# A change to a kernel

A Trainium2 kernel in raw Bass. Each change is traced through the code before it is run; then its result is given, and at the end why.

## The inputs

From the reference program:

~~~python
D_MODEL = 1024
BATCH = 1
SEQ = 1024
DEPTH = 1
DEC_BATCH = 8
DEC_SEQ = 1
PAST_LEN = 8192
PAGE_SIZE = 128
D_MIX = D_MODEL
D_HGRN = D_MIX // 2
D_S5 = D_MIX - D_HGRN
HGRN_HEAD_DIM = 128
HGRN_HEADS = D_HGRN // HGRN_HEAD_DIM
HGRN_CHUNK = 64
S5_GROUP_CH = 16
S5_GROUPS = D_S5 // S5_GROUP_CH
S5_STATE = 64
D_FF = ((8 * D_MODEL // 3 + 127) // 128) * 128
CONV_W = 3
D_IN_PROJ = 4 * D_HGRN + D_S5
ALPHA = (2 * DEPTH) ** 0.25
BETA = (8 * DEPTH) ** -0.25
LN_EPS = 1e-5
RMS_EPS = 1e-6
F_FLOOR = 1e-20
kernel_name = "hymba_hgrn2_s5_convffn_deepnorm_step"
~~~

The reference program's inputs, by name, type and shape:

~~~text
x_prompt: float32 [1, 1024, 1024]
x_sample: float32 [8, 1, 1024]
state_hgrn: float32 [1, 8, 4, 128, 128]
state_s5_re: float32 [1, 8, 32, 64]
state_s5_im: float32 [1, 8, 32, 64]
cache_ffn_conv: float32 [1, 8, 2, 5632]
w_in: float32 [1, 1024, 2560]
hgrn_lb_logits: float32 [1, 512]
hgrn_norm_g: float32 [1, 128]
s5_lambda_re: float32 [1, 32, 64]
s5_lambda_im: float32 [1, 32, 64]
s5_log_dt: float32 [1, 32]
s5_b_re: float32 [1, 32, 64, 16]
s5_b_im: float32 [1, 32, 64, 16]
s5_c_re: float32 [1, 32, 16, 64]
s5_c_im: float32 [1, 32, 16, 64]
s5_d: float32 [1, 512]
w_glu: float32 [1, 512, 512]
w_out: float32 [1, 1024, 1024]
ln1_g: float32 [1, 1024]
ln1_b: float32 [1, 1024]
w_ffn_up: float32 [1, 1024, 5632]
ffn_conv_w: float32 [1, 3, 5632]
ffn_conv_b: float32 [1, 5632]
w_ffn_down: float32 [1, 2816, 1024]
ln2_g: float32 [1, 1024]
ln2_b: float32 [1, 1024]
~~~

## The kernel

This version passes the check below. Parts that the changes do not touch are left out, as marked.

~~~python
import concourse.bass as bass
from concourse import mybir
from contextlib import ExitStack
F32 = mybir.dt.float32
F32R = mybir.dt.float32r
ALU = mybir.AluOpType
ACT = mybir.ActivationFunctionType
P = 128
D = 1024
KD = D // P
TP = 1024
NS = 8
T = TP + NS
NB = 3
CW = T // NB
# ... lines 16 to 31 left out
F_FLOOR = 1e-20
PARTS = [(0, 4), (4, 4), (8, 4), (12, 4), (16, 6)]
NK = max(n for _, n in PARTS[:-1])
QW = T // 4
TWO_PI_1 = 6.28125
TWO_PI_2 = 0.0019350051879882812
TWO_PI_3 = 3.019916050e-07
INV_TWO_PI = 0.15915494309189535
ROUND = 12582912.0
PI_SAFE = 3.1415925
U_N, F_N, GLU_N, OUT_N, FFN_N = 0, 4, 16, 20, 22
Y_GROUPS = [(0, 2, 4), (1, 3, 5), (6,), (7,)]
LEVELS = [1, 2, 4, 8, 16, 32, 64]
LAST = [(m, b) for m in range(2) for b in range(NB)] + [(m, b) for b in range(NB) for m in range(2, KD)]
HELD = 2 * NB
ACT_LEVEL = 6
HB = CH // 2
SB = CH // 4
LAST_BANKS = [3 * m + b for m, b in LAST[:HELD]]
# ... lines 51 to 62 stand in the diff
def unit_of(kind, h):
    return F_N + 3 * h + kind
DIRECT = (14, 15)
def rows_of(n):
    if n < GLU_N:
        return list(range(KD))
    if n < OUT_N:
        return list(range(HEADS))
    return list(range(HEADS, KD)) + list(range(HEADS))
PART = 1.32
Z_AFTER = {1: "z", 2: "zh", 3: "zl"}
LO_BEGIN, LO_END = 11, OUT_N + 2
LO_AFTER = 2
X_BUFS = 6
START = (3, 2)
WARM = 10
S5_STEPS = [("s5_prep",), ("s5_k",), ("s5_w", 0), ("s5_w", 1), ("s5_d", 0), ("s5_d", 1), ("s5_y", 0), ("s5_y", 2)]
S5_SLOTS = [
    ("11", "1", "1", "3", "3", "6 wvl", "1", "1 v"),
# ... lines 82 to 92 left out
def order():
    o, queue = [], []
    def unit(n, parts=None):
        last = len(rows_of(n)) - 1
# ... lines 97 to 110 left out
    def run(step, h):
# ... lines 112 to 120 left out
        elif step in ("a+", "b+"):
            o.append(("hp_a", h + 1, "ab".index(step[0])))
# ... lines 123 to 126 left out
        elif step in ("kt", "kv", "o"):
            o.append((step, h - 1))
        elif step in ("f0", "f1", "f2"):
# ... lines 130 to 144 left out
        elif step[:2] == "ms":
            o.append(("ms", h - 1, int(step[2])))
# ... lines 147 to 165 left out
        elif step in ("zh", "zl"):
# ... lines 167 to 232 left out
def bank_uses():
# ... lines 234 to 236 left out
    for s in ORDER:
# ... lines 238 to 245 left out
        elif s[0] == "ms":
            names.append(s)
        elif s[0] in parts:
            names += [s + (x,) for x in parts[s[0]]]
    return {name: (i % 2, i // 2) for i, name in enumerate(names)}
USES = bank_uses()
AHEAD_BANK = USES[("ms", HEADS - 1, 1)][0]
# ... lines 253 to 267 left out
def stages():
    out = [("up", j) for j in range(PARTS[0][1])]
    for q, (j0, nk) in enumerate(PARTS[1:]):
# ... lines 271 to 273 left out
def slot(j, x):
    return 7 if x == "S4" and j % 2 else COMBOS.index(x)
# ... lines 276 to 281 left out
HI_COUNT = {w: i + 1 for i, w in enumerate(JOBS)}
LO_COUNT = {w: i + 1 for kinds in (("combo",), ("tile", "down", "last")) for i, w in enumerate(w for w in JOBS if w[0] in kinds)}
SUM_COUNT = {("combo", j, x): len(SUMS) * (j - PLAIN) + i + 1 for j in range(PLAIN, JT) for i, x in enumerate(SUMS)}
def group_count(j, name):
    return len(GROUPS) * (j - PLAIN) + [g for g, _ in GROUPS].index(name) + 1
def piece_count(j, name):
    return len(PIECES) * (j - PLAIN) + PIECES.index(name) + 1
def mix_count(j, name):
    return len(MIXES) * (j - PLAIN) + MIXES.index(name) + 1
def part_of(j):
    return max(q for q, (j0, _) in enumerate(PARTS) if j0 <= j)
# ... lines 293 to 311 left out
    before, user = {}, {}
# ... lines 313 to 321 left out
class Lane:
    def __init__(self, eng, own):
        self.eng, self.own, self.count, self.last = eng, own, {}, None
    def __call__(self, ins, event=None, by=1):
        if isinstance(event, tuple):
            ins.then_inc(event[0], by)
            self.last = event
            return event
        sem = self.own if event is None else event
# ... lines 331 to 333 left out
        self.last = (sem, self.count[key])
        return self.last
    def sync(self, token=None):
        token = token or self.last
        if token:
            self.eng.wait_ge(*token)
def layer(nc, xT, w_units, w_v, w_glu, w_out, w_up, w_dn, s5q, s5p, dskip, lbl, normg, lnp, convp, s0, cache_old,
          yT, hp, s5st, cache_new, hs, cache_row0):
    ctx = ExitStack()
    with ctx:
# ... lines 344 to 356 left out
        ones_ln = sb("ones_ln", [P, P])
# ... lines 358 to 360 left out
        psum = ctx.enter_context(nc.psum_tensor("psum", [P, 8, 512], F32))
# ... lines 362 to 419 left out
        R = sb("R", [P, KD, T])
# ... lines 421 to 430 left out
        sqacc = RS[:, 0:2 * CW].rearrange("p (i n) -> p i n", i=2)
# ... lines 432 to 437 left out
        hb = [sb(f"hb{i}", [P, T]) for i in range(2)]
# ... lines 439 to 455 left out
        act_own, dve_own, pool_own = sems("act_own dve_own pool_own")
        small_in, consts, dconsts = sems("small_in consts dconsts")
        xs_in, ks_out = sem("xs_in"), sem("ks_out")
        row_in = [sem(f"row_in{i}") for i in range(KD)]
# ... lines 460 to 481 left out
        racc2, mean2, xc2, sq2, sq_used = sems("racc2 mean2 xc2 sq2 sq_used")
        var2, rstd2, t2, y_ready = sems("var2 rstd2 t2 y_ready")
        y_last = sem("y_last")
        rest_done, t2_pool = sems("rest_done t2_pool")
# ... lines 486 to 496 left out
        def banks(slot):
            return psum[:, 3 * slot:3 * slot + 3, 0:CW]
# ... lines 499 to 521 left out
        def blk(b):
            return slice(CW * b, CW * b + CW)
        def evacuated_last(m, b):
            return last_evac, LAST.index((m, b)) + 1
        def square(n):
            if n >= KD * (NB - 1) + SQ_SLOTS:
                return hb[1][:, blk(n % KD - SQ_SLOTS)]
            return ub[n % SQ_SLOTS // NB][:, blk(n % NB)]
        end_mean = hb[0][:, blk(0)]
        end_square = hb[1][:, blk(END)]
        rstd = psum[:, 7, 0:CW]
# ... lines 533 to 546 left out
        def staged(m):
            return (RS[:, :], ub[0][:, 2:2 + T], ub[1][:, 2:2 + T], hb[1][:, :])[STAGE[m]]
# ... lines 549 to 567 left out
        def t_sums(x):
            return rows(R, *t_place(x))
        def t_low(x):
            return rows(TR, *t_place(x))
        def t_high(x):
            p = int(x[2])
            if x[:2] in ("T3", "T2"):
                return TH[:, 2 * p + ("T3", "T2").index(x[:2]), :, :]
# ... lines 576 to 581 left out
        def a_row(j):
            return RS[:, :] if j == held_row else hb[0][:, :]
# ... lines 584 to 592 left out
        def _(sp):
# ... lines 594 to 597 left out
            def load_x(k):
                if k >= X_BUFS:
                    sp.wait_ge(x_lo, k - X_BUFS + 1)
                sp.dma_start(xb[k % X_BUFS], xT[k]).then_inc(row_in[k], 16)
# ... lines 602 to 636 left out
            for k in range(KD):
                if k == X_BUFS:
                    sp.wait_ge(x_lo, KD)
                sp.dma_start(V[:, k, :], w_v[k]).then_inc(row_in[k], 16)
            sp.dma_start(XS[:, :, :], xT[:, :, TP:T].rearrange("k p n -> p k n")).then_inc(xs_in, 16)
            sp.dma_start(cache_row0, cache_old[:, 1, :]).then_inc(y_out, 16)
            for step in ORDER:
# ... lines 644 to 670 left out
                elif kind == "hp_load":
# ... lines 672 to 675 left out
                    for i, dst in enumerate((FZ, Q)):
# ... lines 677 to 726 left out
                elif kind == "res_load":
# ... lines 728 to 730 left out
                    for m in range(KD):
                        sp.dma_start(R[:, m, :], xT[m]).then_inc(row_in[m], 16)
# ... lines 733 to 785 left out
            for b0, b1 in ((0, 2), (2, NB)):
                sp.wait_ge(x1_hi, KD * b1)
                for m in range(KD):
                    sp.dma_start(rscr[m][:, CW * b0:CW * b1], R[:, m, CW * b0:CW * b1]).then_inc(r_saved[b0 // 2], 16)
            for (kind, j), before, nxt in zip(STAGES[1:], STAGES, STAGES[2:] + [None]):
# ... lines 791 to 823 left out
                else:
# ... lines 825 to 829 left out
                    for m in range(KD):
                        if m >= 4:
                            weights_in(("last", j, m))
                        sp.dma_start(R[:, m, :], rscr[m]).then_inc(row_in[m], 16)
                    store_cache(JT - 1)
            for b in range(NB):
                for n, m in enumerate(range(KD) if b < END else END_ACT + END_DVE):
                    if b == END and m in END_DVE:
                        sp.wait_ge(y_last, END_DVE.index(m) + 1)
                    else:
                        sp.wait_ge(y_ready, KD * b + n + 1)
                    sp.dma_start(yT[m][:, blk(b)], R[:, m, blk(b)]).then_inc(y_out, 16)
# ... lines 842 to 848 left out
        def _(act):
# ... lines 850 to 853 left out
            def split_hi(n, count, slot, width):
# ... lines 855 to 857 left out
                me(act.activation(wh[slot][:, 0:width], raw[slot][:, 0:width], ACT.Copy), hi_done)
            def out_hi(m):
                act.wait_ge(stage_in[m - 2], 16)
                act.wait_ge(*freed(("kv", HEADS - 1, 1)))
                me(act.activation(WOH[m - 2][:, :], WOR[m - 2][:, :], ACT.Copy), wo_hi)
            for k in range(KD):
                act.wait_ge(row_in[k], 16)
                me(act.activation(XH[:, k, :], xb[k % X_BUFS], ACT.Copy), x_hi)
                if k == 0:
                    act.wait_ge(w0_in, 16)
                    me(act.activation(wh[0][:, half_w[0]], raw[0][:, half_w[0]], ACT.Copy), w0_hi)
                if k == 1:
                    act.wait_ge(loaded[0], 16)
                    me(act.activation(wh[0][:, half_w[1]], raw[0][:, half_w[1]], ACT.Copy), hi_done)
# ... lines 872 to 879 left out
            for step in ORDER:
                kind, c = step[0], step[1]
                if kind == "unit":
# ... lines 883 to 886 left out
                    if c < GLU_N:
# ... lines 888 to 899 left out
                        if c < F_N:
                            for b in range(NB):
                                nn = min(CW, TP - b * CW) // L
                                me(act.activation(dst[:, 0:TP].rearrange("p (t n) -> p n t", t=L)[:, 43 * b:43 * b + nn, :],
                                                  psum[:, 3 * s + b, 0:nn * L].rearrange("p (n t) -> p n t", t=L), ACT.Copy))
                            me(act.activation(dst[:, TP:T], psum[:, 3 * s + 2, CW - NS:CW], ACT.Copy), evacuated(c))
# ... lines 906 to 908 left out
                        else:
                            me(act.activation(b3(dst), banks(s), ACT.Copy), evacuated(c))
# ... lines 911 to 922 left out
                elif kind == "zh":
                    act.wait_ge(z_ready, c + 1)
                    me(act.activation(XH[:, HEADS + c, :], zb[c], ACT.Copy), z_hi)
                elif kind == "values":
                    ps, fr = use((kind, c, ""))
                    me(act.activation(V[:, c, :] if c < NC else Vs[:, :], ps if c < NC else ps[:, 0:P], ACT.Copy), fr)
                elif kind == "s5_w":
                    for i in (step[2],):
                        ps, fr = use((kind, c, i))
                        me(act.activation(BT[i][:, :, :], ps.rearrange("p (r n) -> p r n", r=PR), ACT.Copy), fr)
# ... lines 933 to 940 left out
                elif kind == "hp_sig":
# ... lines 942 to 946 left out
                    me(act.activation(K[c % 2][:, :], fz[:, :], ACT.Sigmoid, scale=-1.0))
# ... lines 948 to 953 left out
                elif kind == "s0_scale":
                    act.wait_ge(s0_in, 16 * (c + 1))
                    act.wait_ge(qp_ready, c + 1)
                    for b in range(NS):
                        me(act.activation(S0[:, b, :], S0[:, b, :], ACT.Copy, scale=FZ[c % 2][:, TP + b:TP + b + 1]),
                           sf_ready if b == NS - 1 else None)
                elif kind == "level" and step[2] >= ACT_LEVEL:
# ... lines 961 to 965 left out
                    if l == ACT_LEVEL:
                        act.wait_ge(*freed(("level", c, ACT_LEVEL - 1)))
                        for j in range(CH // SB):
                            k = block_of(j)
                            me(act.activation(sc[k, :, k], DG[k, :, :], ACT.Copy), dg_used if j == CH // SB - 1 else None)
                    x = ps[:, 0:NC * hh].rearrange("p (c x) -> p c x", x=hh)
                    for k in range(0, CH, 2 * hh):
                        me(act.activation(sc[k:k + hh, :, k + hh:k + 2 * hh], x[k:k + hh], ACT.Copy), fr if k + 2 * hh == CH else None)
                elif kind == "kt":
                    if c:
                        act.wait_ge(o_full, NB * c)
                    for b in range(2):
                        ps, fr = use((kind, c, b))
                        me(act.activation(KT[:, 4 * b:4 * b + 4, :], ps.rearrange("p (c n) -> p c n", c=4), ACT.Copy), fr)
                elif kind == "o":
                    if c:
                        act.wait_ge(o_out, 16 * c)
                    for b in range(2):
                        ps, fr = use((kind, c, b))
                        me(act.activation(O[:, 512 * b:512 * b + 512], ps, ACT.Copy), fr)
                    ps, fr = use((kind, c, "s"))
                    me(act.activation(O[:, TP:T], ps[:, 0:NS], ACT.Copy), fr)
                    me.sync()
                    for b in range(NB):
                        me(act.activation(KTQ[:, blk(b)], O[:, blk(b)], ACT.Square), sq_ready)
                    exp_and_ln()
                    held["exp_and_ln"] = True
                elif kind == "ms":
# ... lines 994 to 998 left out
                    me(act.activation(KTQ[:, blk(b)], ps[:, 0:CW], ACT.Ln, bias=eps_rms[:, :]), fr)
                    me.sync()
                    me(act.activation(KTQ[:, blk(b)], KTQ[:, blk(b)], ACT.Exp, scale=-0.5), rms_e)
                elif kind == "gelu":
# ... lines 1003 to 1005 left out
                    me(act.activation(XH[:, c, 0:TP].rearrange("p (n t) -> p n t", t=L), ys[c][:, NS:NS + NL, :], ACT.Copy))
                    me(act.activation(XH[:, c, TP:T], ys[c][:, 0:NS, 0], ACT.Copy), g_hi)
                elif kind == "mix":
                    act.wait_ge(mm_done, OUT_N)
                    if c < HEADS - 1:
                        act.wait_ge(ab_rows_in[c], 16 * (GC + 1))
                        me(act.activation(XH[:, c, :], zb[c], ACT.Copy), m_hi)
                    else:
                        b = step[2]
                        act.wait_ge(o_full, NB * c + b + 1)
                        me(act.activation(XH[:, c, blk(b)], O[:, blk(b)], ACT.Copy), m_hi)
                elif kind == "wv":
                    for k in range(KD):
                        act.wait_ge(row_in[k], 32)
                        me(act.activation(WVH[:, k, :], V[:, k, :], ACT.Copy), wv_hi)
                elif kind == "s5_param":
# ... lines 1022 to 1025 left out
                    me(act.activation(sm[:, 3, :], sm[:, 1, :], ACT.Exp, scale=float(L)))
# ... lines 1027 to 1031 left out
            def hi(w):
# ... lines 1033 to 1052 left out
                act.activation(dst, src, ACT.Copy).then_inc(w_hi, 1)
            def layer_norm1():
# ... lines 1055 to 1057 left out
                for b in range(NB):
                    for m in range(KD):
                        act.wait_ge(xc1, KD * b + m + 1)
                        n = KD * b + m - SQ_SLOTS
                        if n >= 0:
                            act.wait_ge(*square_used(n))
                        me(act.activation(square(KD * b + m), R[:, m, blk(b)], ACT.Square), sq1)
# ... lines 1065 to 1071 left out
                    me(act.activation(hb[0][:, blk(b)], psum[:, 7, 0:CW], ACT.Ln, bias=eps_ln[:, :]))
                    me.sync()
                    me(act.activation(hb[0][:, blk(b)], hb[0][:, blk(b)], ACT.Exp, scale=-0.5), rstd1)
                    for m in range(KD):
                        act.wait_ge(t1, KD * b + m + 1)
                        r = R[:, m, blk(b)]
                        me(act.activation(r, r, ACT.Identity, scale=ln_sb[:, 0, m:m + 1], bias=ln_sb[:, 1, m:m + 1]))
                        me.sync()
                        me(act.activation(XH[:, m, blk(b)], r, ACT.Copy), x1_hi)
            layer_norm1()
            def evacuate_tile(j, s):
# ... lines 1083 to 1092 left out
                act.activation(b3(ub[s][:, 2:2 + T]), banks(s), ACT.Copy).then_inc(u_full, 1)
                act.activation(b3(hb[s][:, :]), banks(s), ACT.Identity, scale=cp[s][:, 2:3], bias=cp[s][:, 3:4]).then_inc(h_full[s], 1)
            def take(j, name, group, s, b, bank):
                act.wait_ge(group_done, group_count(j, group))
                act.wait_ge(conv_done, 2 * (j - 1) + s + 1)
                act.activation(ubq(s, b), psum[:, bank, 0:QW], ACT.Copy).then_inc(piece, 1)
            def tap(j, s):
# ... lines 1100 to 1107 left out
                act.activation(hb[s][:, :], ub[s][:, 2:2 + T], ACT.Identity, scale=cp[s][:, 2:3], bias=cp[s][:, 3:4]).then_inc(h_full[s], 1)
            def silu(j):
                act.wait_ge(conv_done, 2 * j + 2)
                act.activation(hb[1][:, :], hb[1][:, :], ACT.Silu).then_inc(silu_done, 1)
            def gated_hi(j):
# ... lines 1113 to 1116 left out
                act.activation(gated("H", j - PARTS[q][0]), a_row(j), ACT.Copy).then_inc(a_hi, 1)
            def high(x):
                act.wait_ge(t_sum, T_SUMS.index(x) + 1)
                if x[:2] in ("T1", "T4"):
                    act.wait_ge(tile_done, 2 * (PLAIN - 1))
                act.activation(t_high(x), t_sums(x), ACT.Copy).then_inc(t_hi, 1)
            for s in range(2):
                evacuate_tile(0, s)
            for (kind, j), before, nxt in zip(STAGES[1:], STAGES, STAGES[2:] + [None]):
# ... lines 1126 to 1211 left out
                        act.wait_ge(*stored_down(before[1], 7))
                    tap(j, 1)
                elif kind == "down":
                    silu(before[1])
                    for m in range(4, KD):
                        hi(("down", j, m))
                    for w in todo:
                        hi(w)
                else:
                    act.wait_ge(group_done, group_count(JT - 1, GROUPS[-1][0]))
                    gated_hi(held_row)
                    for m in range(2, KD):
                        if m == 4:
                            silu(JT - 1)
                            gated_hi(JT - 1)
                        act.wait_ge(*in_raw(LOAD["last", j, m]))
                        n = PARTS[j][1] * P
                        act.activation(XH[:, m, 0:n], raw[m % 2][:, 0:n], ACT.Copy).then_inc(w_hi, 1)
            exp_and_ln()
# ... lines 1231 to 1248 stand in the diff
                me.sync()
                me(act.activation(rstd, hb[0][:, blk(b)], ACT.Exp, scale=-0.5), rstd2)
                if b == END:
                    me(act.activation(hb[0][:, blk(b)], hb[0][:, blk(b)], ACT.Exp, scale=-0.5), rstd2)
            def affine(b, m):
                me(act.activation(R[:, m, blk(b)], R[:, m, blk(b)], ACT.Identity,
                                  scale=ln_sb[:, 2, m:m + 1], bias=ln_sb[:, 3, m:m + 1]), y_ready)
            squares(0)
            inverse(0)
            for m in range(KD):
# ... lines 1259 to 1271 stand in the diff
                    act.wait_ge(t2_pool, END_POOL.index(m) + 1)
                else:
                    act.wait_ge(t2, 2 * KD + m - len(END_POOL) + 1)
                affine(END, m)
        @block.gpsimd
        def _(pool):
            me = Lane(pool, pool_own)
            def split_lo(n, slot, width):
                pool.wait_ge(hi_done, n + 1)
                me(pool.tensor_tensor(wl[slot][:, 0:width], raw[slot][:, 0:width], wh[slot][:, 0:width].bitcast(F32), ALU.subtract), lo_done)
            me(pool.memset(ident[:, :], 0.0))
            me.sync()
            me(pool.affine_select(out=ident[:, :], in_=ident[:, :], compare_op=ALU.not_equal, fill=1.0, base=0,
                                  pattern=[[-1, P]], channel_multiplier=1))
            me(pool.memset(U[:, :, :], 0.0))
            me(pool.memset(TM[:, :, :], 0.0))
            me(pool.memset(H5[0][:, :, :], 0.0))
            me(pool.memset(H5[1][:, :, :], 0.0))
# ... lines 1290 to 1293 left out
            for l, hh in enumerate(LEVELS[:ACT_LEVEL - 1]):
# ... lines 1295 to 1316 left out
            def add_squares_x1(b, m):
# ... lines 1318 to 1321 left out
                pool.tensor_tensor(a, square(KD * b) if m == 1 else a, square(KD * b + m), ALU.add).then_inc(sq1_low, 1)
            for b in range(NB):
                acc = hb[1][:, blk(b)]
                top = KD - 1 if b < NB - 1 else KD - 2
                for m in range(1, top + 1):
# ... lines 1327 to 1332 left out
                    summed = me(pool.tensor_tensor(acc, R[:, 0, blk(b)] if m == 1 else acc, R[:, m, blk(b)], ALU.add),
# ... lines 1334 to 1348 left out
                    n = PARTS[j][1] * P
                    dst, high = (XL[:, x, 0:n], XH[:, x, 0:n]) if kind == "last" and x >= 2 else (wl[x % 4][:, 0:n], wh[x % 4][:, 0:n])
                    src = raw[x % 2][:, 0:n]
                pool.tensor_tensor(dst, src, high.bitcast(F32), ALU.subtract).then_inc(w_lo, 1)
            for w in JOBS:
                if w[0] != "combo":
                    if w == ("tile", 1, 1):
                        pool.wait_ge(x1_lo, KD * NB)
                    elif w == ("last", len(PARTS) - 1, 3):
                        pool.wait_ge(a_lo, JT)
                    lo(w)
            def add_squares(b, m):
                pool.wait_ge(sq2, KD * b + m + 1)
                a = sqacc[:, 0, :]
                if m == 1 and b:
                    pool.wait_ge(var2, b)
                pool.tensor_tensor(a, square(KD * b) if m == 1 else a, square(KD * b + m), ALU.add).then_inc(sq_used, 1)
                pool.wait_ge(sq_used, 4 * b + m)
# ... lines 1367 to 1372 stand in the diff
                        me.sync(summed)
                    summed = me(pool.tensor_tensor(acc, R[:, 0, blk(b)] if m == 1 else acc, R[:, m, blk(b)], ALU.add),
                                racc2 if m == top else None)
                    if b and m == 3 - b:
                        for k in range(1, 5):
                            add_squares(b - 1, k)
                        pool.wait_ge(sq_high, 2 * (NB + b))
                        pool.tensor_tensor(sqacc[:, 0, :], sqacc[:, 0, :], sqacc[:, 1, :], ALU.add).then_inc(sq2_all, 1)
            pool.wait_ge(var2, END)
            a = sqacc[:, 0, :]
            for i in range(1, END_SUMMED):
                pool.wait_ge(sq2, KD * END + i + 1)
                if i > 1:
# ... lines 1386 to 1395 stand in the diff
                me.sync(off[m])
                pool.tensor_tensor(R[:, m, blk(END)], R[:, m, blk(END)], hb[0][:, blk(END)], ALU.mult).then_inc(t2_pool, 1)
        @block.tensor
        def _(pe):
            def product(slot, k, xh, xl, b, first, last):
                w_h, w_l = wh[slot][:, k * P:(k + 1) * P], wl[slot][:, k * P:(k + 1) * P]
                for p_, (w, x) in enumerate(((w_h, xh), (w_h, xl), (w_l, xh))):
                    ins = nc.tensor.matmul(psum[:, 3 * slot + b, 0:CW], w, x[:, k, blk(b)],
                                           start=(first and p_ == 0), stop=(last and p_ == 2))
                return ins
            def products(slot, k, xh, xl, first, last, needs=((), (), ())):
                w_h, w_l = wh[slot][:, k * P:(k + 1) * P], wl[slot][:, k * P:(k + 1) * P]
                for p_, (w, x) in enumerate(((w_h, xh), (w_h, xl), (w_l, xh))):
                    for event in needs[p_]:
                        pe.wait_ge(*event)
                    for b in range(NB):
                        ins = nc.tensor.matmul(psum[:, 3 * slot + b, 0:CW], w, x[:, k, CW * b:CW * b + CW],
                                               start=(first and p_ == 0), stop=(last and p_ == 2))
# ... lines 1414 to 1422 left out
            def out_rows(i, rows):
                m, b = OUTS[i]
                for k in rows:
                    w_h, w_l = (w[m - 2][:, k * P:(k + 1) * P] for w in (WOH, WOL))
                    for p_, (w, x) in enumerate(((w_h, XH), (w_h, XL), (w_l, XH))):
                        last = nc.tensor.matmul(psum[:, out_bank(i), 0:CW], w, x[:, k, blk(b)],
# ... lines 1429 to 1434 left out
            for i in range(WARM):
                nc.tensor.matmul(psum[:, 5, 0:P], ones_rms[:, :], ones_ln[:, :], start=True, stop=True)
            for step in ORDER:
# ... lines 1438 to 1464 left out
                elif kind == "ahead":
                    pe.wait_ge(*freed(("ms", HEADS - 1, 1)))
                    pe.wait_ge(wo_lo, 1)
                    out_rows(0, AHEAD)
                elif kind == "values":
# ... lines 1470 to 1473 left out
                    for k in range(KD):
                        if c == NC:
                            pe.wait_ge(row_in[k], 32)
# ... lines 1477 to 1481 left out
                        for p_, (x, w) in enumerate(((XH, WVH), (XH, WVL), (XL, WVH))):
# ... lines 1483 to 1504 left out
                elif kind == "s5_d":
# ... lines 1506 to 1508 left out
                    for q in (step[2],):
                        for i, x in enumerate(("re", "im")):
# ... lines 1511 to 1518 left out
                elif kind == "s5_y":
                    pe.wait_ge(h5_ready, c + 1)
                    pe.wait_ge(t_in, 16 * L * (c + 1))
                    for q in (step[2],):
# ... lines 1523 to 1525 left out
                        for n, pair in enumerate(pairs):
                            for e, g in enumerate(pair):
                                nc.tensor.matmul(o[n][e], TM[:, g, :], U[:, g, 0:NS + NL], start=(n == 0), stop=False, skip_group_check=True)
                        for n, pair in enumerate(pairs):
                            for i in range(2):
                                for e, g in enumerate(pair):
# ... lines 1532 to 1607 left out
                elif kind == "ms":
# ... lines 1609 to 1611 left out
                    u.done(nc.tensor.matmul(u.ps[:, 0:CW], ones_rms[:, :], KTQ[:, blk(b)], start=True, stop=True))
# ... lines 1613 to 1626 left out
            def mean_x1(b):
# ... lines 1628 to 1630 left out
                if b < NB - 1:
                    nc.tensor.matmul(psum[:, 6, 0:CW], ones_ln[:, :], hb[1][:, blk(b)], start=True, stop=True).then_inc(mean1, 1)
                    return
                nc.tensor.matmul(psum[:, 6, 0:CW], ones_ln[:, :], hb[1][:, blk(b)], start=True, stop=False)
                pe.wait_ge(out_evac, 6 * (b + 1))
                nc.tensor.matmul(psum[:, 6, 0:CW], ones_ln[:, :], R[:, KD - 1, blk(b)], start=False, stop=True).then_inc(mean1, 1)
            def variance_x1(b):
                if b < NB - 1:
# ... lines 1639 to 1641 left out
                    nc.tensor.matmul(psum[:, 7, 0:CW], ones_ln[:, :], sqacc[:, 0, :], start=True, stop=True).then_inc(var1, 1)
# ... lines 1643 to 1645 left out
                nc.tensor.matmul(psum[:, 7, 0:CW], ones_ln[:, :], sqacc[:, 0, :], start=True, stop=False)
                pe.wait_ge(sq_high, 2 * (b + 1))
                nc.tensor.matmul(psum[:, 7, 0:CW], ones_ln[:, :], sqacc[:, 1, :], start=False, stop=True).then_inc(var1, 1)
            for bank in range(2):
                pe.wait_ge(free[bank], sum(1 for b, k in USES.values() if b == bank))
            for i, (m, b) in enumerate(OUTS):
# ... lines 1652 to 1680 left out
            def three(bank, w, k, xh, xl, start, stop, go_on=False):
                w_h, w_l = w
                for p_, (a, x) in enumerate(((w_h, xh), (w_h, xl), (w_l, xh))):
                    ins = nc.tensor.matmul(psum[:, bank, 0:CW], a[:, k * P:(k + 1) * P], x, start=(start and p_ == 0), stop=(stop and p_ == 2),
# ... lines 1685 to 1702 left out
            def quarters(bank, w, k, xh, xl, start, stop, go_on):
                w_h, w_l = w
                for p_, (a, x) in enumerate(((w_h, xh), (w_h, xl), (w_l, xh))):
# ... lines 1706 to 1708 left out
            def up_pair(j, before):
                e = j - PLAIN
                for name, combo in GROUPS:
# ... lines 1712 to 1742 left out
                    if e == 0 and product_of in ("P4", "P5", "P6", "P7"):
                        x = {"P4": "T4", "P5": "T1", "P6": "T2", "P7": "T3"}[product_of] + name[2]
                        pe.wait_ge(t_lo, T_PARTS.index(x) + 1)
# ... lines 1746 to 1767 left out
            for (kind, j), before in zip(STAGES[1:], STAGES):
                if kind == "up" and j < PLAIN:
                    plain_pair(j)
                elif kind == "up":
                    up_pair(j, before)
                elif kind == "down":
                    down(j, before)
            q, (j0, nk) = len(PARTS) - 1, PARTS[-1]
            def group(i, ks):
                m, b = LAST[i]
                bank = LAST_BANKS[i % HELD]
                for k in ks:
                    r = slice(k * P, (k + 1) * P)
                    w_h, w_l = (wh[m][:, r], wl[m][:, r]) if m < 2 else (XH[:, m, r], XL[:, m, r])
                    for p_, (w, x) in enumerate(((w_h, "H"), (w_h, "L"), (w_l, "H"))):
                        last = nc.tensor.matmul(psum[:, bank, 0:CW], w, gated(x, k)[:, blk(b)],
                                                start=(k == 0 and p_ == 0), stop=(k == nk - 1 and p_ == 2))
                if k == nk - 1:
# ... lines 1786 to 1794 stand in the diff
                pe.wait_ge(*evacuated_last(KD - 1, b))
                nc.tensor.matmul(psum[:, 6, 0:CW], ones_ln[:, :], R[:, KD - 1, blk(b)], start=False, stop=True).then_inc(mean2, 1)
            def variance(b):
                pe.wait_ge(sq2_all, b + 1)
                if b:
                    pe.wait_ge(t2, KD * b)
                nc.tensor.matmul(psum[:, 7, 0:CW], ones_ln[:, :], sqacc[:, 0, :], start=True, stop=True).then_inc(var2, 1)
            for i in range(HELD):
                m, b = LAST[i]
                if b == 0:
                    pe.wait_ge(*low_done(("last", q, m)))
                if i == 0:
                    pe.wait_ge(a_lo, held_row)
                    pe.wait_ge(mix, mix_count(JT - 1, "C111"))
                if i == NB:
                    pe.wait_ge(mix, mix_count(JT - 1, "C211"))
                group(i, range(NK))
            for k in range(NK, nk):
                pe.wait_ge(a_lo, j0 + k + 1)
                for i in range(HELD):
                    group(i, [k])
            for i in range(HELD, len(LAST)):
                m, b = LAST[i]
# ... lines 1818 to 1827 stand in the diff
                    else:
                        mean(END)
                    group(i, range(cut, nk))
                else:
                    group(i, range(nk))
                if (m, b) == (3, 1):
                    mean(0)
                elif (m, b) == (6, 1):
# ... lines 1836 to 1842 stand in the diff
                pe.wait_ge(sq2, KD * END + n + 1)
                nc.tensor.matmul(psum[:, 7, 0:CW], ones_ln[:, :], square(KD * END + n), start=(n == END_SUMMED), stop=False)
            pe.wait_ge(rest_done, 2)
            nc.tensor.matmul(psum[:, 7, 0:CW], ones_ln[:, :], end_square, start=False, stop=False)
            pe.wait_ge(sq2_all, NB)
            nc.tensor.matmul(psum[:, 7, 0:CW], ones_ln[:, :], sqacc[:, 0, :], start=False, stop=True).then_inc(var2, 1)
        @block.vector
        def _(dve):
            me = Lane(dve, dve_own)
            TT, TS, STT = dve.tensor_tensor, dve.tensor_scalar, dve.scalar_tensor_tensor
            def use(name):
                b, k = USES[name]
                dve.wait_ge(fill[b], k + 1)
                return psum[:, 6 + b, :], (free[b], k + 1)
            me(dve.memset(ones_rms[:, :], 1.0 / P))
            me(dve.memset(ones_ln[:, :], 1.0 / D), dconsts)
            me(dve.memset(eps_rms[:, :], RMS_EPS))
            me(dve.memset(dk[:, :, :], 0.0))
            me(dve.memset(psum[:, 6:8, 0:P], 0.0))
            me(dve.memset(eps_ln[:, :], LN_EPS), dconsts)
            def do(ins, event=None):
                me(ins, event)
                me.sync()
            def S(i):
# ... lines 1867 to 1879 left out
            def s5_angle():
# ... lines 1881 to 1887 left out
                do(STT(S(9), S(10), -TWO_PI_1, S(9), ALU.mult, ALU.add))
                do(STT(S(9), S(10), -TWO_PI_2, S(9), ALU.mult, ALU.add))
                do(STT(S(9), S(10), -TWO_PI_3, S(9), ALU.mult, ALU.add))
# ... lines 1891 to 1950 left out
            def s5_prep(c):
# ... lines 1952 to 1957 left out
                for i, (x, y) in enumerate(((bre, bim), (bim, bre))):
# ... lines 1959 to 1973 left out
                do(STT(CA[1][:, :, :, :].rearrange("p r t j -> p (r t j)"), ta5[:, 0:PR * (L + 1) * 16], -1.0,
# ... lines 1975 to 1989 left out
            def s5_k(c):
                for q in range(2):
# ... lines 1992 to 1996 left out
                    do(STT(KS[:, q, 0:16], eye16[:, :], dk[:, c, q:q + 1], KS[:, q, 0:16], ALU.mult, ALU.add), k_ready)
# ... lines 1998 to 2001 left out
            def s5_d(c):
# ... lines 2003 to 2045 left out
                t4 = [x[:, 32 * i:32 * i + 32].rearrange("p (r b) -> p r b", b=NS) for i, x in enumerate((ta5, ta5, ta5, ta5))]
# ... lines 2047 to 2061 left out
            def hp_a(h, stage):
# ... lines 2063 to 2073 left out
                k0, q1 = (halves(x[h % 2], 1)[i][:, :, 0] for i, x in enumerate((K, QP)))
                me(STT(neighbours(h), k0, float(P), q1, ALU.mult, ALU.mult), qp_ready)
# ... lines 2076 to 2105 left out
            def kv(h):
                if h:
                    dve.wait_ge(hp_saved, 16 * h)
                for b in range(2):
                    ps, fr = use(("kv", h, b))
                    for i in range(4):
                        k = 4 * b + i
                        me.sync()
                        me(STT(S_all[:, k + 1, :], S_all[:, k, :], decay(h, CH)[:, k:k + 1], ps[:, i * P:(i + 1) * P], ALU.mult, ALU.add),
                           fr if i == 3 else None)
                me.sync()
            def vb(h):
                dve.wait_ge(sf_ready, h + 1)
                dve.wait_ge(vb_in, 16 * (h + 1))
                for k in range(NS):
                    me(STT(S0[:, k, :], VB[:, k, :], K[h % 2][:, TP + k:TP + k + 1], S0[:, k, :], ALU.mult, ALU.add),
                       sn_ready if k == NS - 1 else None)
            def fin(h, b):
# ... lines 2124 to 2130 left out
                me(STT(O[:, blk(b)], O[:, blk(b)], ng[:, :], SG[h % 2][:, blk(b)], ALU.mult, ALU.mult), o_full)
# ... lines 2132 to 2144 left out
            for step in ORDER:
# ... lines 2146 to 2200 left out
                elif kind == "unit" and c >= OUT_N:
                    m = c - OUT_N
                    dve.wait_ge(mm_done, c + 1)
                    dve.wait_ge(row_in[m], 48)
                    me(STT(b3(R[:, m, :]), b3(R[:, m, :]), ALPHA, banks(c % 2), ALU.mult, ALU.add), evacuated(c))
            def evacuate(i):
                m, b = OUTS[i]
                dve.wait_ge(out_done, i + 1)
                dve.wait_ge(row_in[m], 48)
                r = R[:, m, blk(b)]
                me(STT(r, r, ALPHA, psum[:, out_bank(i), 0:CW], ALU.mult, ALU.add), out_evac)
            def center_x1(b):
                dve.wait_ge(mean1, b + 1)
                for m in range(KD):
                    me(TT(R[:, m, blk(b)], R[:, m, blk(b)], psum[:, 6, 0:CW], ALU.subtract), xc1)
            def add_squares(b):
                a = sqacc[:, 1, :]
                for m in (6, 7):
# ... lines 2219 to 2221 left out
                    me(TT(a, square(KD * b + 5) if m == 6 else a, square(KD * b + m), ALU.add), sq_high)
            def scale_x1(b):
                def low(m):
                    dve.wait_ge(x1_hi, KD * b + m + 1)
                    me(TT(XL[:, m, blk(b)], R[:, m, blk(b)], XH[:, m, blk(b)].bitcast(F32), ALU.subtract), x1_lo)
                dve.wait_ge(rstd1, b + 1)
                for m in range(KD):
                    me(TT(R[:, m, blk(b)], R[:, m, blk(b)], hb[0][:, blk(b)], ALU.mult), t1)
                    if m >= LOW_AFTER:
                        low(m - LOW_AFTER)
                    if b < NB - 1 and m in (4, 7):
                        evacuate(OUTS.index((6 if m == 4 else 7, b + 1)))
# ... lines 2234 to 2238 left out
            for i, (m, b) in enumerate(OUTS):
# ... lines 2240 to 2258 left out
            def low(x):
                dve.wait_ge(t_hi, T_PARTS.index(x) + 1)
                dve.tensor_tensor(t_low(x), t_sums(x), t_high(x).bitcast(F32), ALU.subtract).then_inc(t_lo, 1)
            def combine_rows(p, part):
                b11, b12, b21, b22 = rows(R, 0, 2 * p), rows(R, 0, 2 * p + 1), rows(R, KH, 2 * p), rows(R, KH, 2 * p + 1)
# ... lines 2264 to 2272 left out
            def add_up(j, x):
# ... lines 2274 to 2279 left out
                s2, s3 = half(WS, COMBOS.index("S2")), half(WS, COMBOS.index("S3"))
# ... lines 2281 to 2302 left out
            def conv(j, s):
# ... lines 2304 to 2306 left out
                h_, u_, w = hb[s], ub[s], cp[s]
                STT(h_[:, 0:TP], u_[:, 1:1 + TP], w[:, 1:2], h_[:, 0:TP], ALU.mult, ALU.add)
                STT(h_[:, TP:T], w[:, 12:20], w[:, 1:2], h_[:, TP:T], ALU.mult, ALU.add).then_inc(h0_ready, 1)
                dve.wait_ge(h0_ready, 2 * j + s + 1)
                STT(h_[:, 0:TP], u_[:, 0:TP], w[:, 0:1], h_[:, 0:TP], ALU.mult, ALU.add)
                STT(h_[:, TP:T], w[:, 4:12], w[:, 0:1], h_[:, TP:T], ALU.mult, ALU.add).then_inc(conv_done, 1)
            def gate(j):
# ... lines 2314 to 2316 left out
                TT(a_row(j), hb[0][:, :], hb[1][:, :], ALU.mult).then_inc(a_ready, 1)
# ... lines 2318 to 2331 left out
            for (kind, j), before, nxt in zip(STAGES[1:], STAGES, STAGES[2:] + [None]):
# ... lines 2333 to 2414 left out
                elif kind == "down":
                    conv(before[1], 1)
                    for m in range(KD):
# ... lines 2418 to 2420 left out
                        if j == 0:
                            STT(r, r, ALPHA, banks(m % 2), ALU.mult, ALU.add).then_inc(down_evac, 1)
                        else:
                            TT(r, r, banks(m % 2), ALU.add).then_inc(down_evac, 1)
                        if m == 0:
                            gate(before[1])
                        elif m == 5:
                            low_up(k, "A11")
                            add_up(k, "S3")
                        elif m == 6:
                            add_up(k, "S2")
                            low_up(k, "S3")
                            add_up(k, "S1")
                        elif m == 7:
                            add_up(k, "S4")
                            for x in ("S2", "S1", "A12", "S4", "A22"):
                                low_up(k, x)
                else:
                    gated_lo(held_row)
                    conv(JT - 1, 1)
# ... lines 2441 to 2447 stand in the diff
            def add_last_squares(b):
                a = sqacc[:, 1, :]
                if b:
                    dve.wait_ge(var2, b)
                for m in (6, 7):
                    dve.wait_ge(sq2, KD * b + m + 1)
                    if m > 6:
                        dve.wait_ge(sq_high, 2 * (NB + b) + 1)
                    TT(a, square(KD * b + 5) if m == 6 else a, square(KD * b + m), ALU.add).then_inc(sq_high, 1)
# ... lines 2457 to 2483 stand in the diff
                    add_last_squares(0)
                elif (m, b) == (6, 1):
                    scale(0, range(3))
                elif (m, b) == (7, 1):
                    scale(0, range(3, KD))
                    center(1)
# ... lines 2490 to 2510 stand in the diff
                r = R[:, m, blk(END)]
                me(TT(r, r, rstd, ALU.mult), t2)
            for m in END_DVE:
                dve.wait_ge(t2, 2 * KD + later.index(m) + 1)
                r = R[:, m, blk(END)]
                me(TS(r, r, ln_sb[:, 2, m:m + 1], ln_sb[:, 3, m:m + 1], ALU.mult, ALU.add), y_last)
_OUTS = [((KD, P, T), "yT"), ((HEADS, P, P), "hp"), ((HEADS, P, 2, PR, NS + 1), "s5st"),
         ((2 * JT, P, 2 + NS), "cache_new"), ((NS, HEADS, P, P), "hs"), ((NS, 2 * FF), "cache_row0")]
def _layout(x_prompt, x_sample, state_hgrn, state_s5_re, state_s5_im, cache_ffn_conv, w_in, hgrn_lb_logits, hgrn_norm_g,
            s5_lambda_re, s5_lambda_im, s5_log_dt, s5_b_re, s5_b_im, s5_c_re, s5_c_im, s5_d, w_glu, w_out, ln1_g, ln1_b,
            w_ffn_up, ffn_conv_w, ffn_conv_b, w_ffn_down, ln2_g, ln2_b):
    import numpy as np
    def tiles(w, kt, nt):
        return w.reshape(kt, P, nt, P).transpose(2, 1, 0, 3).reshape(nt, P, kt * P)
    x = np.concatenate([x_prompt[0], x_sample[:, 0]], axis=0)
    win = tiles(w_in[0], KD, 20)
    order_in = [16 + c for c in range(4)] + [b + h for h in range(4) for b in (4, 0, 12)]
    up = [t + JT * s for t in range(JT) for s in range(2)]
# ... lines 2529 to 2568 left out
~~~

## The check

Each version is built for the chip and then run in the instruction-level simulator with its race detector on. The run must end, and the outputs must be finite and agree with the reference within bounds. A version can fail by a data race, a semaphore race, a deadlock, NaN or inf, wrong values, a read of memory that it has not written, or a refusal by the build. The simulator fills memory that was never written with NaN and refuses most reads of bytes that still belong to an earlier tile.

## Change 1, to the kernel above

~~~diff
--- before.py
+++ after.py
@@ -51,12 +51,10 @@
 SQ_SLOTS = 6
 END = NB - 1
 SHIFT_OF = 6
-END_SQUARES = (6, 0, 1, 2, 3, 4, 7, 5)
 END_SUMMED = 5
 END_POOL = (0, 1)
 END_ACT = (2, 0, 3, 1, 4)
 END_DVE = (5, 6, 7)
-LATE = (6, 7)
 LOW_AFTER = 2
 OUTS = [(m, b) for b in range(NB) for m in range(2, KD)]
 AHEAD = [*range(HEADS, KD), *range(HEADS - 1)]
@@ -1231,18 +1229,19 @@
             for s in range(2):
                 act.wait_ge(cache_out[s], 16 * JT)
             act.wait_ge(a_lo, JT)
-            def squares(b):
-                for i, m in enumerate(range(KD) if b < END else END_SQUARES):
-                    if b == END and m >= SHIFT_OF:
+            def squares(b, ms=range(KD)):
+                for m in ms:
+                    if b == END:
+                        act.wait_ge(xc2, KD)
                         act.wait_ge(*evacuated_last(m, b))
                     else:
-                        act.wait_ge(xc2, KD * b + m + 1)
-                    n = KD * b + i - SQ_SLOTS
+                        act.wait_ge(xc2, KD * (b + 1) + m + 1)
+                    n = KD * b + m - SQ_SLOTS
                     if 0 <= n < KD * (NB - 1) and n % KD < 5:
                         act.wait_ge(sq_used, 4 * (n // KD) + max(n % KD, 1))
                     elif 0 <= n < KD * (NB - 1):
                         act.wait_ge(sq_high, 2 * (NB + n // KD) + max(n % KD - 5, 1))
-                    me(act.activation(square(KD * b + i), R[:, m, blk(b)], ACT.Square), sq2)
+                    me(act.activation(square(KD * b + m), R[:, m, blk(b)], ACT.Square), sq2)
             def inverse(b):
                 act.wait_ge(var2, b + 1)
                 me(act.activation(hb[0][:, blk(b)], psum[:, 7, 0:CW], ACT.Ln, bias=eps_ln[:, :]))
@@ -1259,13 +1258,18 @@
                 act.wait_ge(t2, m + 1)
                 affine(0, m)
             squares(1)
+            squares(END, range(END_SUMMED))
             inverse(1)
+            squares(END, [END_SUMMED])
             for m in range(KD):
-                if m == LATE[0]:
-                    act.wait_ge(mean2, END)
-                    squares(END)
+                if m == SHIFT_OF:
+                    act.wait_ge(mean2, END + 1)
+                    squares(END, [SHIFT_OF])
                 act.wait_ge(t2, KD + m + 1)
                 affine(1, m)
+            squares(END, [KD - 1])
+            act.wait_ge(mean2, NB + 1)
+            me(act.activation(end_mean, psum[:, 0, 0:CW], ACT.Copy), sq2)
             inverse(END)
             for m in END_ACT:
                 if m in END_POOL:
@@ -1367,6 +1371,8 @@
             for b in range(NB):
                 acc = hb[1][:, blk(b)]
                 top = (KD - 1, KD - 2, SHIFT_OF - 1)[b]
+                if b == END:
+                    pool.wait_ge(xc2, KD)
                 for m in range(1, top + 1):
                     pool.wait_ge(*evacuated_last(m, b))
                     if m > 1:
@@ -1386,10 +1392,9 @@
                     me.sync(summed)
                 summed = me(pool.tensor_tensor(a, square(KD * END) if i == 1 else a, square(KD * END + i), ALU.add),
                             sq2_all if i == END_SUMMED - 1 else None)
-            pool.wait_ge(rest_done, 1)
+            pool.wait_ge(sq2, KD * NB + 1)
             off = {}
             for m in END_POOL:
-                pool.wait_ge(xc2, KD * END + m + 1)
                 off[m] = me(pool.tensor_tensor(R[:, m, blk(END)], R[:, m, blk(END)], end_mean, ALU.subtract))
             pool.wait_ge(rstd2, NB + 1)
             for m in END_POOL:
@@ -1786,9 +1791,12 @@
                     last.then_inc(last_done, 1)
             def mean(b):
                 pe.wait_ge(racc2, b + 1)
+                if b == END:
+                    nc.tensor.matmul(psum[:, 0, 0:CW], ones_ln[:, :], hb[1][:, blk(b)], start=True, stop=False)
+                    return
                 if b:
-                    pe.wait_ge(xc2, KD * b)
-                if b == 0 or b == END:
+                    pe.wait_ge(xc2, KD * (b + 1))
+                if b == 0:
                     nc.tensor.matmul(psum[:, 6, 0:CW], ones_ln[:, :], hb[1][:, blk(b)], start=True, stop=True).then_inc(mean2, 1)
                     return
                 nc.tensor.matmul(psum[:, 6, 0:CW], ones_ln[:, :], hb[1][:, blk(b)], start=True, stop=False)
@@ -1818,10 +1826,13 @@
                 if b == 0:
                     pe.wait_ge(*low_done(("last", q, m)))
                 pe.wait_ge(last_evac, i - HELD + 1)
-                if (m, b) in ((2, 2), (5, 2), (6, 2)):
+                if (m, b) in ((SHIFT_OF, 0), (2, 2), (5, 2), (6, 2)):
                     cut = 2 if m == 2 else NK
                     group(i, range(cut))
-                    if m == 2:
+                    if b == 0:
+                        pe.wait_ge(rest_done, 1)
+                        nc.tensor.matmul(psum[:, 7, 0:CW], ones_ln[:, :], hb[1][:, blk(END)], start=True, stop=True).then_inc(mean2, 1)
+                    elif m == 2:
                         mean(1)
                     elif m == 5:
                         variance(1)
@@ -1836,7 +1847,7 @@
                     variance(0)
             for m in range(SHIFT_OF, KD):
                 pe.wait_ge(*evacuated_last(m, END))
-                last = nc.tensor.matmul(psum[:, 0, 0:CW], ones_ln[:, :], R[:, m, blk(END)], start=(m == SHIFT_OF), stop=(m == KD - 1))
+                last = nc.tensor.matmul(psum[:, 0, 0:CW], ones_ln[:, :], R[:, m, blk(END)], start=False, stop=(m == KD - 1))
             last.then_inc(mean2, 1)
             pe.wait_ge(t2, 2 * KD)
             for n in range(END_SUMMED, KD):
@@ -2441,7 +2452,7 @@
                     gate(JT - 1)
                     gated_lo(JT - 1)
             def center(b):
-                dve.wait_ge(mean2, b + 1)
+                dve.wait_ge(mean2, b + 2)
                 for m in range(KD):
                     dve.wait_ge(*evacuated_last(m, b))
                     me(TT(R[:, m, blk(b)], R[:, m, blk(b)], psum[:, 6, 0:CW], ALU.subtract), xc2)
@@ -2457,27 +2468,34 @@
             def scale(b, ms=range(KD)):
                 dve.wait_ge(rstd2, b + 1)
                 for m in ms:
-                    dve.wait_ge(xc2, KD * b + m + 1)
+                    dve.wait_ge(xc2, KD * (b + 1) + m + 1)
                     me(TT(R[:, m, blk(b)], R[:, m, blk(b)], rstd, ALU.mult), t2)
-            def shift(m, event=None):
+            def add_row(m):
+                a = hb[1][:, blk(END)]
+                if m == 1:
+                    dve.wait_ge(*evacuated_last(1, END))
+                else:
+                    me.sync(shifted["sum"])
+                shifted["sum"] = me(TT(a, R[:, 0, blk(END)] if m == 1 else a, R[:, m, blk(END)], ALU.add),
+                                    rest_done if m == SHIFT_OF - 1 else None)
+            def shift(m):
                 r = R[:, m, blk(END)]
-                return me(STT(r, psum[:, 6, 0:CW], -KD / SHIFT_OF, r, ALU.mult, ALU.add), event)
+                shifted[m] = me(STT(r, psum[:, 7, 0:CW], -KD / SHIFT_OF, r, ALU.mult, ALU.add), xc2)
             shifted = {}
             for i, (m, b) in enumerate(LAST):
-                if (m, b) == (SHIFT_OF, END):
-                    dve.wait_ge(mean2, NB)
-                    for n in range(SHIFT_OF, KD):
-                        dve.wait_ge(row_in[n], 64)
-                        shifted[n] = shift(n)
-                if (m, b) == (KD - 1, END):
-                    for n in range(SHIFT_OF - 1):
-                        dve.wait_ge(*evacuated_last(n, END))
-                        shift(n, xc2)
-                if b == END and m >= SHIFT_OF:
+                if b == END and m >= 2:
                     me.sync(shifted[m])
                 dve.wait_ge(last_done, i + 1)
                 dve.wait_ge(row_in[m], 64)
                 me(TT(R[:, m, blk(b)], R[:, m, blk(b)], psum[:, LAST_BANKS[i % HELD], 0:CW], ALU.add), last_evac)
+                if b == 0 and m == 2:
+                    add_row(1)
+                if b == 0 and 2 <= m < SHIFT_OF:
+                    add_row(m)
+                elif b == 0 and m >= SHIFT_OF:
+                    dve.wait_ge(mean2, 1)
+                    for n in range(4) if m == SHIFT_OF else range(4, KD):
+                        shift(n)
                 if (m, b) == (3, 1):
                     center(0)
                 elif (m, b) == (5, 1):
@@ -2490,21 +2508,20 @@
                 elif (m, b) == (3, 2):
                     add_last_squares(1)
                 elif (m, b) == (5, 2):
-                    scale(1, range(LATE[0]))
-            dve.wait_ge(*evacuated_last(SHIFT_OF - 1, END))
-            shift(SHIFT_OF - 1, xc2)
-            scale(1, LATE)
+                    scale(1, range(SHIFT_OF))
+                elif (m, b) == (6, 2):
+                    scale(1, range(SHIFT_OF, KD))
             dve.wait_ge(mean2, NB + 1)
             mean = psum[:, 0, 0:CW]
-            me(dve.tensor_copy(end_mean, mean), rest_done)
-            me.sync()
-            me(STT(end_square, mean, -float(KD), end_mean, ALU.mult, ALU.mult), rest_done)
             later = [m for m in range(KD) if m not in END_POOL]
             off = {}
             for m in later:
-                dve.wait_ge(sq2, KD * END + END_SQUARES.index(m) + 1)
+                dve.wait_ge(sq2, KD * END + m + 1)
                 r = R[:, m, blk(END)]
                 off[m] = me(TT(r, r, mean, ALU.subtract))
+                if m == later[0]:
+                    dve.wait_ge(sq2, KD * NB + 1)
+                    me(STT(end_square, mean, -float(KD), end_mean, ALU.mult, ALU.mult), rest_done)
             dve.wait_ge(rstd2, NB)
             for m in later:
                 me.sync(off[m])
~~~

### Trace

1. Hunks in order.
- H1: drops END_SQUARES, LATE.
- H2: ACT `squares(b, ms)`; block END waits `xc2 >= KD` and last_evac; others `xc2 >= KD*(b+1)+m+1`.
- H3: ACT squares END 0..4 before `inverse(1)`, 5 after, 6 behind `mean2 >= 3`, 7 after the affines; new Copy of bank 0 into `end_mean` (hb[0] block 0) on sq2.
- H4: pool sum for END waits `xc2 >= KD`.
- H5: pool waits `sq2 >= 25` in place of rest_done 1 and xc2.
- H6: PE `mean(END)` opens bank 0, stop=False, no increment; `mean(1)` waits `xc2 >= 16`.
- H7: PE, inside group (6,0): wait rest_done 1, matmul of hb[1] block 2 into bank 7, mean2.
- H8: bank 0 tail matmuls start=False.
- H9: `center` waits `mean2 >= b+2`.
- H10: DVE `add_row` into hb[1] block 2; `shift` reads bank 7, moved to b == 0, on xc2.
- H11: scale(1) rest moved to (6,2); end_mean copy removed; end_square STT moved into the `later` loop.

2. Indices. NB=3, END=2, KD=8, HELD=6. LAST: i=0..2 (0,b), i=3..5 (1,b), i=6..11 (2..7,0), i=12..17 (2..7,1), i=18..23 (2..7,2). LAST_BANKS=[0,1,2,3,4,5], bank = i%6.

3. Semaphore counts.
- mean2: bank 7 matmul at i=10 gives 1, mean(0) after (3,1) 2, mean(1) at (2,2) 3, tail 4. `center(0)` waits 2, `center(1)` 3, ACT and DVE wait NB+1=4. All match.
- xc2: shifts 1..8, center(0) 9..16, center(1) 17..24. `squares(0)` waits 9..16, `scale(1)` 17..24, mean(1) 16. All match.
- sq2: 1..16, END rows 17..24 in order 0..7, Copy 25 = `KD*NB+1`.
- rest_done: add_row(5) gives 1, end_square STT gives 2, PE waits 2. Consistent.

4. Bank 0 group. `mean(END)` is issued at (6,2), i=22. The last group on bank 0 is i=18; its evacuation is last_evac 19. PE's loop wait at i=22 is `last_evac >= i-HELD+1` = 17, but `racc2 >= 3` follows pool's `evacuated_last(5, END)` = last_evac 22, which covers 19. i=22 and i=23 use banks 4 and 5, so no start=True clears bank 0's written bits before the start=False tail. ACT Copy and DVE reads of bank 0: DVE's first subtract (m=2) waits `sq2 >= 19` and runs before the wait `sq2 >= 25`.

5. Question: do ACT and DVE read bank 0 together? Both are released by `mean2 >= 4`. ACT issues `activation(end_mean, psum[:, 0, 0:CW], Copy)`; DVE issues `TT(r, r, mean, subtract)` for m=2 after `sq2 >= 19`, long met. Nothing orders the two. The Trainium skill, page PSUM, states that any two different engines on one bank × quadrant raise PSUM_COLLISION, ScalarE read against VectorE read included, with wrong data for the readers. Later DVE reads of bank 0 come behind `sq2 >= 25` and are ordered; the m=2 read is not. This is an unordered bank conflict on every schedule.

6. Bank 7 at i=10. The earlier users of bank 7, `up_pair` groups and ACT's takes, lie in left-out lines; rest_done 1 comes from DVE after `conv(JT-1, 0)`, which waits for ACT's last take of bank 7. Next writer `variance(0)` waits sq2_all 1, behind squares(0), behind xc2 9, after all shifts on xc2 in count. Closed.

7. `add_row` reads R[:, m, block 2] for m=1..5. For m=0,1, `evacuated_last(1, END)` = 6 covers the writes at i=2 and i=5. For m=2..5 the data is the res reload; `dve.wait_ge(row_in[m], 64)` for the same m stands just before. add_row(2) syncs on add_row(1). Closed for R.

8. The write to hb[1] block 2 in add_row(1). Earlier accesses: ACT `silu(JT-1)` writes hb[1], DVE `gate` reads it, then `gated_lo(JT-1)` waits in left-out lines; the gate's silu wait is left out. a_lo JT is reached before PE finishes the held groups, and DVE waits last_done, so the gate is complete. hb[1] as `staged` for down parts finished earlier still. Closed as far as printed.

9. Pool then writes acc = hb[1] block 2 after `xc2 >= 8`; shifts follow `mean2 >= 1`, which follows the PE read. Closed. Pool acc for b=0,1 touch blocks 0,1 only.

10. Shifts. At i=10 shift(0..3): rows 0,1 were written by evacuations 3 and 6, waited. Rows 2,3 were read by add_row; add_row(5) completed through rest_done, PE, mean2. Shift 4,5 the same. Shift 6 at i=11: row_in[6] waited at i=10, row 7 at i=11. Evacuation for END rows syncs `shifted[m]`; that token is (xc2, count) with `me` counting xc2 calls, 3..8. Closed. Values: a per-column shift common to all eight rows; the mean over shifted rows is taken in bank 0 (pool sum rows 0..5 plus rows 6,7), and end_square = -8·mean², times 1/D summed over 128 partitions gives -mean². Correct.

11. Square slots. square(22), square(23) = hb[1] blocks 0,1. Block 0 was read by mean(0), block 1 by mean(1); `mean2 >= 3` before squares 6 covers both. end_square overwrites hb[1] block 2, read by mean(END), complete at mean2 4. squares END 0..5: n=10..15; waits sq_used 6,7,8 and sq_high 9,9,10, the same slot logic with i=m.

12. Deadlock? ACT squares(END,0..4) needs last_evac up to 21 (row 4, i=20) before inverse(1). PE group 20 needs last_evac 15 only. sq_high 9,10 come from add_last_squares(1) at i=19, needing sq2 16 and var2 1: met. variance(1) at i=21 needs sq2_all 2 from pool at b=2, m=1. DVE evacuates i=21, then scale(1) waits rstd2 2 from inverse(1): reachable. ACT square 6 needs last_evac 23, after scale(1, 0..5), which needs only rstd2 2. Group 22 contains mean(END), needing racc2 3, needing last_evac 22. No cycle.

13. end_mean write by ACT into hb[0] block 0: prior accesses are ACT's Ln write and Exp read in inverse(0), complete since rstd2 1 fed t2, waited. Pool reads after sq2 25. DVE subtract of row m waits its square; PE tail reads of rows 6,7 are done at mean2 4; pool's sum reads done via racc2. Pool subtract of rows 0,1 follows sq2 25, after squares 16,17. Closed. Bank 7 in inverse(END) and tail wait `t2 >= 16` unchanged.

14. Weighing. Counts, values and liveness hold. One fault remains: the ACT Copy and the DVE m=2 subtract read bank 0 with no wait between them. Whether the race detector counts a read against a read on a bank, the Trainium skill does not say; the hardware rule makes it a collision. The forecast is a PSUM bank conflict.

Verdict before the run: it fails with a data race (chance of passing: 35 in 100).

### Result

The version failed with a data race.

~~~text
PsumBankConflict: PSUM bank conflict (core 0): DVE READ(psum) and the earlier Activation READ(psum) both use PSUM bank 0, partitions 0-31, and nothing orders them: the earlier instruction is Activation instruction #827 and engine DVE is only synchronized with Activation instructions through #815.
Prior Instruction I-3285 : ACT Activation wait:S[mean2]>=4 out=[dt.float32@hb0_set:[[1032, 128], [1, 344]]] in=[dt.float32@psum_set:[[4096, 128], [1, 344]], 0, 1, 0] func=ActivationFunctionType.Copy  update:S[sq2]++1
Current Instruction I-16416 : DVE TensorTensor wait:S[sq2]>=19 out=[dt.float32@R_set+2752:[[8256, 128], [1, 344]]] in=[dt.float32@R_set+2752:[[8256, 128], [1, 344]], dt.float32@psum_set:[[4096, 128], [1, 344]]] op=AluOpType.subtract  update:S[dve_own]++1
Prior Instruction Traceback:
  File 
~~~

## Trying a fix

Step 5 found it: Activation #827 is the `end_mean` Copy behind `mean2>=4`; the DVE subtract is row 2's, whose `sq2>=19` orders DVE only through #815. Waiting for the Copy's count, 25, before the first subtract orders every bank 0 read.

~~~diff
--- before.py
+++ after.py
@@ -2516,10 +2516,9 @@
             later = [m for m in range(KD) if m not in END_POOL]
             off = {}
+            dve.wait_ge(sq2, KD * NB + 1)
             for m in later:
-                dve.wait_ge(sq2, KD * END + m + 1)
                 r = R[:, m, blk(END)]
                 off[m] = me(TT(r, r, mean, ALU.subtract))
                 if m == later[0]:
-                    dve.wait_ge(sq2, KD * NB + 1)
                     me(STT(end_square, mean, -float(KD), end_mean, ALU.mult, ALU.mult), rest_done)
             dve.wait_ge(rstd2, NB)
~~~

Count 25 on `sq2` is the Copy itself and follows all eight END squares, so it covers every removed row wait. ACT issues the Copy before `inverse(END)` and needs only `mean2 >= 4`, with no later DVE work, so no cycle arises. `rest_done` still reaches 2. The remaining risk is a fault in the tail that the stopped run never reached. Chance of passing: 88 in 100.

The patched version passed the check.

The pass confirms that the wait for 25 closes the reported pair and that the tail runs to the end (not run on a chip). It cures the fault: the row 2 subtract gives up its overlap with the Copy, and the Copy stays on ACT. "orders DVE only through #815" is misread: by the printed order of ACT instructions #815 is the Exp of `inverse(1)`, known through `rstd2`; row 2's square is #811. "needs only `mean2 >= 4`": in its queue the Copy also follows `t2` 16 and `last_evac` 24, both earlier DVE work.

## Why change 1 failed

The rule comes from the Trainium skill, page PSUM — Partial Sum Buffer: two engines on one bank × quadrant at once collide, read against read included, with an error status and mostly wrong data for the readers. A run on a chip would be affected whenever the two reads overlap (not tried).

Before the change the copy was `dve.tensor_copy(end_mean, mean)`, so one engine's queue held all these reads of the mean.

The trace in hindsight. The forecast was right, and step 5 decided it. The result settles the doubt of step 14: the detector counts a read against a read on one PSUM bank. Steps 6 and 8 rested on left-out lines (the earlier users of bank 7, the waits in `gate` and `gated_lo`). The patched version keeps those accesses, and the simulator raised nothing on them.

To carry over. When a PSUM read moves to another engine, list every other engine's access to that bank in the same 32-partition quadrants, and check that a wait or a chain of waits orders each pair, reads against reads included. A wait placed after the first read inside a loop does not order that first read.
